# A change to a kernel

A Trainium2 kernel in raw Bass for eight cores. Each change is traced through the code before it is run; then its result is given, and at the end why.

## The inputs

From the reference program:

~~~python
D_MODEL = 1024
BATCH = 8
SEQ = 2048
DEPTH = 2
N_A_LAYERS = DEPTH // 2
N_B_LAYERS = DEPTH - N_A_LAYERS
HEAD_DIM = 64
RWKV_HEADS = D_MODEL // HEAD_DIM
DECAY_LORA = 64
AAA_LORA = 64
GATE_LORA = 160
ATTN_HEADS = D_MODEL // HEAD_DIM
KV_HEADS = 4
GROUP = ATTN_HEADS // KV_HEADS
WINDOW = 128
BLOCK = 128
D_FF = 2816
CONV_WIDTH = 3
RMS_EPS = 1e-6
GN_EPS = 64e-5
NEG_INF = -1e30
def setup_inputs(seed: int = 0) -> dict:
    key = jax.random.key(seed)
    ks = jax.random.split(key, 27)
    nrm = lambda k, shape, scale: jax.random.normal(k, shape, jnp.float32) * scale
    D, NA, NB = D_MODEL, N_A_LAYERS, N_B_LAYERS
    return {
        'x': nrm(ks[0], (BATCH, SEQ, D), 1.0),
        'norm_g': 1.0 + nrm(ks[1], (DEPTH, 4, D), 0.05),
        'mu': jax.random.uniform(ks[2], (NA, 6, D), jnp.float32),
        'w_rkv': nrm(ks[3], (NA, 3, D, D), D ** -0.5),
        'w_decay0': jax.random.uniform(ks[4], (NA, D), jnp.float32, -6.5, -1.5),
        'w_decay1': nrm(ks[5], (NA, D, DECAY_LORA), D ** -0.5),
        'w_decay2': nrm(ks[6], (NA, DECAY_LORA, D), 0.1 * DECAY_LORA ** -0.5),
        'a0': nrm(ks[7], (NA, D), 0.1),
        'a1': nrm(ks[8], (NA, D, AAA_LORA), D ** -0.5),
        'a2': nrm(ks[9], (NA, AAA_LORA, D), 0.5 * AAA_LORA ** -0.5),
        'g1': nrm(ks[10], (NA, D, GATE_LORA), D ** -0.5),
        'g2': nrm(ks[11], (NA, GATE_LORA, D), GATE_LORA ** -0.5),
        'k_k': 0.85 + nrm(ks[12], (NA, D), 0.05),
        'k_a': 1.0 + nrm(ks[13], (NA, D), 0.05),
        'r_k': nrm(ks[14], (NA, RWKV_HEADS, HEAD_DIM), 0.1),
        'gn_g': 1.0 + nrm(ks[15], (NA, D), 0.05),
        'gn_b': nrm(ks[16], (NA, D), 0.01),
        'w_o_rwkv': nrm(ks[17], (NA, D, D), D ** -0.5),
        'kv_g': 1.0 + nrm(ks[18], (D,), 0.05),
        'w_kv': nrm(ks[19], (D, 2 * KV_HEADS * HEAD_DIM), D ** -0.5),
        'w_q': nrm(ks[20], (NB, D, ATTN_HEADS * HEAD_DIM), D ** -0.5),
        'sinks': nrm(ks[21], (NB, ATTN_HEADS), 0.5),
        'w_o_attn': nrm(ks[22], (NB, ATTN_HEADS * HEAD_DIM, D), (ATTN_HEADS * HEAD_DIM) ** -0.5),
        'w_up': nrm(ks[23], (DEPTH, D, 2 * D_FF), D ** -0.5),
        'conv_w': nrm(ks[24], (DEPTH, CONV_WIDTH, 2 * D_FF), CONV_WIDTH ** -0.5),
        'conv_b': nrm(ks[25], (DEPTH, 2 * D_FF), 0.01),
        'w_down': nrm(ks[26], (DEPTH, D_FF, D), D_FF ** -0.5),
    }
~~~

## The kernel

This version passes the check below. Parts that the changes do not touch are left out, as marked.

~~~python
import numpy as np
import concourse.bass as bass
import concourse.mybir as mybir
from contextlib import ExitStack
from concourse.bass_utils import run_bass_kernel_spmd
F32 = mybir.dt.float32
BF16 = mybir.dt.bfloat16
AF = mybir.ActivationFunctionType
ALU = mybir.AluOpType
AX = mybir.AxisListType
T, D, DFF = 2048, 1024, 2816
NCST = 1352
# ... lines 13 to 19 left out
class Waits:
# ... lines 21 to 23 left out
    def wait_ge(self, sem, val):
        if self.done.get(id(sem), 0) < val:
            self.done[id(sem)] = val
            self.e.wait_ge(sem, val)
class KB:
    def __init__(self, nc, es, dram):
        self.nc, self.es, self.d = nc, es, dram
        self.arena = es.enter_context(nc.sbuf_tensor("arena", [128, ASZ // 4], F32))
        self.cst = es.enter_context(nc.sbuf_tensor("cst_sb", [128, NCST], F32))
# ... lines 33 to 41 left out
        self.ident = self.cst[:, 0:128]
# ... lines 43 to 45 left out
        self.blkf = self.cst[:, 512:640]
        self.eps_rms = self.cst[:, 1344:1345]
        self.eps_gn = self.cst[:, 1345:1346]
    def sem(self, name):
        if name not in self.sems:
            self.sems[name] = self.es.enter_context(self.nc.semaphore(name))
        return self.sems[name]
# ... lines 53 to 67 left out
    def bank(self, b, lo=0, hi=512):
        return self.pp[b // 2][:, (b % 2) * 512 + lo: (b % 2) * 512 + hi]
# ... lines 70 to 76 left out
    def run(self, pe=None, act=None, dve=None, pool=None, sp=None):
        with self.nc.Block() as block:
            if pe is not None:
                @block.tensor
                def _(e):
                    self.wpe.e = e
                    pe(e, self.wpe)
            if act is not None:
                @block.scalar
                def _(e):
                    self.wact.e = e
                    act(e, self.wact)
            if dve is not None:
                @block.vector
                def _(e):
                    self.wdve.e = e
                    dve(e, self.wdve)
            if pool is not None:
                @block.gpsimd
                def _(e):
                    self.wpool.e = e
                    pool(e, self.wpool)
            if sp is not None:
                @block.sync
                def _(e):
# ... lines 102 to 105 left out
def setup(k):
    d = k.d
    d_cst, v_set = k.sem("d_cst"), k.sem("v_set")
    def sp(e, w):
        e.dma_start(out=k.cst[:], in_=d["cst"][:, :]).then_inc(d_cst, 16)
        e.dma_start(out=k.par[:, 0:NPAR], in_=d["par"][:, :]).then_inc(d_cst, 16)
    def dve(e, w):
        w.wait_ge(d_cst, 32)
        e.tensor_copy(k.cstb[:], k.cst[:])
        e.tensor_scalar(k.par[:, NPAR:NPAR + 48], k.par[:, 64:112], -1.0, 1.0, ALU.mult, ALU.add)
        e.tensor_scalar(k.par[:, NPAR + 48:NPAR + 64], k.par[:, 112:128], 0.5, None, ALU.mult)
        e.tensor_scalar(k.par[:, NPAR + 64:NPAR + 72], k.par[:, 136:144], -2.0, 2.0, ALU.mult, ALU.add)
# ... lines 118 to 121 left out
def load_x(k, src, inst):
    k.wreset()
    xin = [k.walloc(D, F32) for _ in range(2)]
    d_xin = [k.sem("d_xin0"), k.sem("d_xin1")]
    p_lx, v_lx, a_lx = k.sem("p_lx"), k.sem("v_lx"), k.sem("a_lx")
# ... lines 127 to 133 left out
    def pe(e, w):
        for tt in range(16):
            n = base + tt
            w.wait_ge(d_xin[tt % 2], 16 * (n // 2 + 1))
            for half in range(2):
                w.wait_ge(v_lx if half == 0 else a_lx, n)
                for j in range(4):
                    c = half * 4 + j
                    ins = e.transpose(k.bank(6 + half, j * 128, (j + 1) * 128), xin[tt % 2][:, c * 128:(c + 1) * 128], k.ident)
# ... lines 143 to 149 left out
    def act(e, w):
        for tt in range(16):
            n = base + tt
            w.wait_ge(p_lx, 2 * n + 2)
            e.activation(k.xT[:, 4:8, tt * 128:(tt + 1) * 128],
                         k.bank(7).rearrange("p (c t) -> p c t", c=4), AF.Copy).then_inc(a_lx, 1)
    k.run(sp=sp, pe=pe, dve=dve, act=act)
def store_x(k, dst):
    k.wreset()
    xo = [k.walloc(D, F32) for _ in range(2)]
    d_xo = [k.sem("d_xo0"), k.sem("d_xo1")]
    p_sx, v_sx, a_sx = k.sem("p_sx"), k.sem("v_sx"), k.sem("a_sx")
    def pe(e, w):
        for tt in range(16):
            for half in range(2):
                w.wait_ge(v_sx if half == 0 else a_sx, tt)
                for j in range(4):
                    c = half * 4 + j
                    ins = e.transpose(k.bank(6 + half, j * 128, (j + 1) * 128), k.xT[:, c, tt * 128:(tt + 1) * 128], k.ident)
# ... lines 169 to 175 left out
    def act(e, w):
        for tt in range(16):
# ... lines 178 to 180 left out
            e.activation(xo[tt % 2][:, 512:1024], k.bank(7), AF.Copy).then_inc(a_sx, 1)
# ... lines 182 to 189 left out
def prenorm(k, gvec, tmp_off, inst):
# ... lines 191 to 194 left out
    a_sq, p_ss, a_rt, v_rs, v_h, g_h0 = (k.sem(n) for n in ("a_sq", "p_ss", "a_rt", "v_rs", "v_h", "g_h0"))
# ... lines 196 to 200 left out
    def act(e, w):
        for tg in range(4):
# ... lines 203 to 209 left out
            e.activation(t1, k.bank(7), AF.Sqrt, bias=k.eps_rms, scale=1.0 / D).then_inc(a_rt, 1)
    def pe(e, w):
        for tg in range(4):
# ... lines 213 to 218 left out
        for tg in range(4):
# ... lines 220 to 228 left out
class PostNorm:
    def __init__(self, k, off, gvec, inst):
# ... lines 231 to 236 left out
        self.p_pr, self.v_po, self.a_ps, self.p_ps, self.a_pt, self.v_pr, self.g_pm, self.v_px = (
            k.sem(n) for n in ("p_pr", "v_po", "a_ps", "p_ps", "a_pt", "v_pr", "g_pm", "v_px"))
# ... lines 239 to 251 left out
    def dve(self, e, w, tg):
# ... lines 253 to 258 left out
        for oc in range(8):
            w.wait_ge(self.g_pm, 8 * P + oc + 1)
            x = k.xT[:, oc, tg * 512:(tg + 1) * 512]
            e.scalar_tensor_tensor(x, self.o[:, oc, :], k.pcol(self.gvec, oc), x, ALU.mult, ALU.add).then_inc(self.v_px, 1)
        w.wait_ge(self.v_px, 8 * P + 8)
    def act(self, e, w, tg):
# ... lines 265 to 271 left out
        e.activation(self.t, k.bank(7), AF.Sqrt, bias=k.eps_rms, scale=1.0 / D).then_inc(self.a_pt, 1)
# ... lines 273 to 278 left out
def lora_weights(k, raw, la, lb, wd2a2, g2w, sel):
    d = k.d
    d_lw, g_lw = k.sem("d_lw"), k.sem("g_lw")
    def pool(e, w):
# ... lines 283 to 285 left out
        e.dma_start(out=wd2a2[0:64, :], in_=d["w_decay2"][:, :]).then_inc(d_lw, 16)
        e.dma_start(out=wd2a2[64:128, :], in_=d["a2"][:, :]).then_inc(d_lw, 16)
        e.dma_start(out=g2w[:, 0, :], in_=d["g2"][0:128, :]).then_inc(d_lw, 16)
        e.dma_start(out=g2w[0:32, 1, :], in_=d["g2"][128:160, :]).then_inc(d_lw, 16)
        e.dma_start(out=sel[0:8], in_=d["sel"][:, :].rearrange("r (b m) -> r b m", b=4)).then_inc(d_lw, 16)
# ... lines 291 to 299 left out
def rwkv(k):
    d, hT = k.d, k.hT
    k.zT = hT
    k.wreset(OFF_X)
    A = lambda n, dt: k.walloc(n, dt, OFF_H)
    la = A(8 * 288, BF16).rearrange("p (k f) -> p k f", k=8)
# ... lines 306 to 313 stand in the diff
    Tp = [A(512, BF16).rearrange("p (n s) -> p n s", n=8) for _ in range(2)]
    Sf = A(512, F32).rearrange("p (c i) -> p c i", c=8)
    Sb = [A(512, BF16).rearrange("p (c i) -> p c i", c=8) for _ in range(2)]
    St = A(128, F32).rearrange("p (c i) -> p c i", c=2)
    Wb = A(128, BF16).rearrange("p (c i) -> p c i", c=2)
    Ub = A(128, BF16).rearrange("p (c i) -> p c i", c=2)
    y = A(512, F32)
    ysq = A(512, BF16)
    d8 = A(8, F32)
    e8 = A(8, F32)
    rd8 = A(8, F32)
    rs8 = A(8, F32)
    rsT = A(128, F32)
# ... lines 327 to 333 stand in the diff
    mix = [A(8 * 512, BF16).rearrange("p (k t) -> p k t", k=8) for _ in range(3)]
    tok = [A(1536, BF16).rearrange("p (x n i) -> p x n i", x=3, n=8) for _ in range(5)]
    ab = [A(1024, BF16).rearrange("p (n t) -> p n t", n=8) for _ in range(4)]
    ak = [A(1024, BF16).rearrange("p (n t) -> p n t", n=8) for _ in range(4)]
    Tf = [A(512, BF16).rearrange("p (n t) -> p n t", n=8) for _ in range(4)]
    gq = A(6 * 512, BF16).rearrange("p (g t) -> p g t", g=6)
    Bz = A(6 * 512, F32).rearrange("p (g t) -> p g t", g=6)
    th = A(1024, F32)
    cum = A(512, F32)
    t3 = A(8 * 65, F32).rearrange("p (n t) -> p n t", n=8)
    t2 = A(512, F32)
    kksq = A(512, BF16)
# ... lines 346 to 351 stand in the diff
    scm = A(512, BF16)
    rdT = A(128, F32)
    raw = k.bf(OFF_Z, 8 * 288).rearrange("p (k f) -> p k f", k=8)
    lora_weights(k, raw, la, lb, wd2a2, g2w, sel)
    hs = [slice(0, 64), slice(64, 128)]
    CS = [slice(n * 64, (n + 1) * 64) for n in range(8)]
    abm = k.cstb[:, 128:256].unsqueeze(1).to_broadcast([128, 8, 128])
    akm = k.cstb[:, 256:384].unsqueeze(1).to_broadcast([128, 8, 128])
    mnm = k.cstb[:, 384:448].unsqueeze(1).to_broadcast([128, 8, 64])
    cen = k.cstb[:, 448:512]
    id64 = k.cstb[:, 1280:1344]
# ... lines 363 to 368 stand in the diff
    w0h, a0h, two_m, rkh, gng8 = (lambda c, v=v: dcol(v, c) for v in range(5))
    eight = lambda ap: ap.rearrange("p (n t) -> p n t", n=8)
    NU = 32
    SLOTS = range(-1, NU + 2)
# ... lines 373 to 380 stand in the diff
    p_vt, a_vt, p_bk, a_bk = (k.sem(n) for n in ("p_vt", "a_vt", "p_bk", "a_bk"))
    p_ab, v_ab, p_mn, v_mn, p_ak, v_ak, g_T0, p_X, a_X, p_T, v_T = (
        k.sem(n) for n in ("p_ab", "v_ab", "p_mn", "v_mn", "p_ak", "v_ak", "g_T0", "p_X", "a_X", "p_T", "v_T"))
    g_cm, g_S0, p_W, a_W, p_U, a_U, p_S, v_St, v_Sb, g_Sf, p_Y = (
        k.sem(n) for n in ("g_cm", "g_S0", "p_W", "a_W", "p_U", "a_U", "p_S", "v_St", "v_Sb", "g_Sf", "p_Y"))
    a_y, p_var, v_e8, g_rs, p_rT, a_rT, p_rs, v_t, g_z1, g_z = (k.sem(n) for n in ("a_y", "p_var", "v_e8", "g_rs", "p_rT", "a_rT", "p_rs", "v_t", "g_z1", "g_z"))
    def chain_done(group):
        return 8 * (group + 1)
    def pe(e, w):
        def proj(bk, i, v):
# ... lines 391 to 401 stand in the diff
                for kk in range(8):
                    e.matmul(out, la[:, kk, lo:hi], hT[:, kk, cur], start=kk == 0, stop=False)
                for kk in range(8):
                    ins = e.matmul(out, lb[:, kk, lo:hi], hT[:, kk, prev], start=False, stop=kk == 7)
                ins.then_inc(p_lo, 1)
        def logits(v):
            tg, c = v // 8, v % 8
            cf = slice(c * 128, (c + 1) * 128)
# ... lines 410 to 419 stand in the diff
            proj(7, 1, v).then_inc(p_k, 1)
        def receptance(v):
            w.wait_ge(a_th, v + 1)
            proj(6, 0, v).then_inc(p_r, 1)
        def key_norm(v):
            w.wait_ge(a_kk, 2 * v + 1)
            w.wait_ge(a_th, v + 1)
            for tb in range(4):
                ins = e.matmul(k.bank(5, 2 * tb, 2 * tb + 2), kksq[:, tb * 128:(tb + 1) * 128], hsel, start=True, stop=True)
            ins.then_inc(p_n8, 1)
        def key_turn(v):
            w.wait_ge(v_rd8, v + 1)
            e.transpose(k.bank(5, 128, 256)[0:8, :], rd8, k.ident).then_inc(p_dT, 1)
        def key_scale(v):
            w.wait_ge(a_dT, v + 1)
            for tb in range(4):
                ins = e.matmul(k.bank(5, tb * 128, (tb + 1) * 128), sel[0:8, tb, :], rdT[0:8, :], start=True, stop=True)
            ins.then_inc(p_d, 1)
        def value(v):
            w.wait_ge(v_bt, v + 1)
# ... lines 440 to 450 stand in the diff
            e.matmul(k.bank(6), k.blkb, rkr, start=True, stop=True).then_inc(p_bo, 1)
        def value_tokens(v):
            w.wait_ge(a_v, v + 1)
            for n in range(8):
                for h in range(2):
                    ins = e.matmul(k.bank(5)[hs[h], CS[n]], vfm[v % 2][hs[h], CS[n]], cen[hs[h], :], start=True, stop=True)
            ins.then_inc(p_vt, 1)
        def key_tokens(v):
            w.wait_ge(v_B, v + 1)
            w.wait_ge(v_bt, v + 1)
            w.wait_ge(g_kt, v + 1)
# ... lines 462 to 467 left out
        def matrices_b(u):
            b, r = bt[u % 2], ar[u % 5]
            w.wait_ge(v_bt, u + 1)
# ... lines 471 to 482 left out
        def matrices_k(u):
            w.wait_ge(g_kt, u + 1)
# ... lines 485 to 515 left out
        def step_w(s):
            q = s // 8
            if s % 8 == 0:
                w.wait_ge(v_ak, 2 * q + 2)
                w.wait_ge(a_vt, 2 * q + 2)
                w.wait_ge(a_bk, 2 * q + 2)
                w.wait_ge(v_T, 5 * (2 * q + 2))
                w.wait_ge(g_S0, 1)
            w.wait_ge(v_Sb, s)
            for j, u, n, c in units_of(s):
                for h in range(2):
                    out = BD[hs[h], j * 64:(j + 1) * 64]
                    e.matmul(out, ak[u % 4][hs[h], n, 0:64], tok[u % 5][hs[h], 0, n, :], start=True, stop=False)
                    ins = e.matmul(out, ar[u % 5][hs[h], n, 0, :], Sb[n % 2][hs[h], c, :], start=False, stop=True)
            ins.then_inc(p_W, 1)
        def step_u(s):
            w.wait_ge(a_W, s + 1)
            for j, u, n, c in units_of(s):
                for h in range(2):
                    ins = e.matmul(BD[hs[h], 128 + j * 64:128 + (j + 1) * 64], Tf[u % 4][hs[h], n, :], Wb[hs[h], j, :], start=True, stop=True)
            ins.then_inc(p_U, 1)
        def step_s(s):
            w.wait_ge(a_U, s + 1)
            for j, u, n, c in units_of(s):
                for h in range(2):
                    out = BD[hs[h], 256 + j * 64:256 + (j + 1) * 64]
# ... lines 542 to 548 stand in the diff
                    e.matmul(out, Sb[n % 2][hs[h], c, :], ar[u % 5][hs[h], n, 1, :], start=True, stop=False)
# ... lines 550 to 591 stand in the diff
            if a:
                gate(v)
                key_scale(v)
            if ch: step_w(s + 2)
            if b: level(u, 4)
            if ch: step_u(s + 2)
            if a: value(v)
            if b: level(u, 5)
            if ch: step_s(s + 2)
            if a: bonus(v)
            if ch: step_w(s + 3)
            if b: level(u, 6)
            if ch: step_u(s + 3)
            if a:
# ... lines 606 to 628 stand in the diff
            w.wait_ge(v_sc, v)
            w.wait_ge(v_m, v)
# ... lines 631 to 640 stand in the diff
            w.wait_ge(v_sc, v + 1)
            w.wait_ge(g_kt, v)
            w.wait_ge(g_kb, v)
            w.wait_ge(g_A, v)
            w.wait_ge(v_r, v)
            w.wait_ge(g_pc, v)
            e.activation(t3[:, :, 1:65], eight(cum), AF.Exp, scale=-0.5 * C0)
            e.activation(t2, cum, AF.Exp, bias=mln2, scale=0.5 * C0).then_inc(a_ex, 1)
        def key_turn(v):
            w.wait_ge(p_dT, v + 1)
# ... lines 651 to 657 stand in the diff
            w.wait_ge(v_bv, v - 1)
            e.activation(vfm[v % 2], k.bank(5), AF.Copy).then_inc(a_v, 1)
        def gate(v):
            g = v // 2
            w.wait_ge(p_g, v + 1)
            w.wait_ge(g_z, 2 * (g - 3) + 2)
            e.activation(gq[:, (g % 3) * 2 + v % 2, :], k.bank(7), AF.Identity, scale=gng8(v % 8)).then_inc(a_g, 1)
        def value_tokens(v):
            w.wait_ge(p_vt, v + 1)
            w.wait_ge(p_Y, chain_done((v - 5) // 2))
            e.activation(tok[v % 5][:, 0], eight(k.bank(5)), AF.Copy).then_inc(a_vt, 1)
        def key_tokens(v):
            w.wait_ge(p_bk, v + 1)
            e.activation(tok[v % 5][:, 1:3], k.bankb(7).rearrange("p (x n i) -> p x n i", x=2, n=8), AF.Copy).then_inc(a_bk, 1)
        def powers(u, s):
            w.wait_ge(p_X, 5 * u + s)
            if s < 5:
                e.activation(XX[s % 2].rearrange("p x n s -> p (x n s)"), AB[:, :], AF.Copy).then_inc(a_X, 1)
            else:
                e.activation(XX[s % 2][:, 1], eight(AB[:, 512:1024]), AF.Copy).then_inc(a_X, 1)
        def step_w(s):
            w.wait_ge(p_W, s + 1)
            e.activation(Wb.rearrange("p c i -> p (c i)"), BD[:, 0:128], AF.Copy, scale=-1.0).then_inc(a_W, 1)
        def step_u(s):
            w.wait_ge(p_U, s + 1)
            w.wait_ge(p_Y, s)
            e.activation(Ub.rearrange("p c i -> p (c i)"), BD[:, 128:256], AF.Copy).then_inc(a_U, 1)
        def output(m):
            w.wait_ge(p_Y, 4 * m + 4)
            w.wait_ge(p_var, m)
# ... lines 688 to 707 stand in the diff
            if b: powers(u, 3)
            if a:
                key_turn(v)
                gate(v)
            if ch: step_w(s + 2)
            if b: powers(u, 4)
            if ch: step_u(s + 2)
            if a: value(v)
            if b: powers(u, 5)
            if ch:
                step_w(s + 3)
                step_u(s + 3)
            if a:
# ... lines 721 to 737 stand in the diff
            for kk in range(8):
                if kk + 1 < 8:
                    w.wait_ge(v_mix, 8 * tg + kk)
                    delta(kk + 1)
                w.wait_ge(v_xx, 8 * tg + kk + 1)
                for i, mu in enumerate((0, 2, 3)):
# ... lines 744 to 750 stand in the diff
            e.tensor_scalar(rmb, th[:, 512:1024], k.pcol(17, v % 8), two_m(v % 8), ALU.mult, ALU.add).then_inc(v_m, 1)
        def key(v):
            w.wait_ge(v_m, v + 1)
            w.wait_ge(p_k, v + 1)
            w.wait_ge(a_kk, 2 * v + 2)
            w.wait_ge(g_kt, v)
            w.wait_ge(v_rkr, v)
            e.tensor_tensor(k2, k.bank(7), rmb, ALU.mult).then_inc(v_k2, 1)
        def key_norm(v):
            w.wait_ge(p_n8, v + 1)
            w.wait_ge(v_rd8, v)
            e.tensor_scalar(d8, k.bank(5, 0, 8), 1e-24, None, ALU.max).then_inc(v_d8, 1)
            w.wait_ge(v_d8, v + 1)
            w.wait_ge(p_dT, v)
            e.reciprocal(rd8, d8).then_inc(v_rd8, 1)
        def key_scale(v):
            w.wait_ge(p_d, v + 1)
            w.wait_ge(g_kb, v + 1)
            w.wait_ge(p_bk, v - 1)
            e.tensor_tensor(bt[v % 2], k.bank(5), kkn, ALU.mult).then_inc(v_bt, 1)
        def receptance(v):
            w.wait_ge(p_r, v + 1)
            w.wait_ge(a_ex, v + 1)
            w.wait_ge(p_Y, chain_done((v - 5) // 2))
            e.tensor_tensor(ar[v % 5][:, :, 1, :], eight(k.bank(6)), t3[:, :, 1:65], ALU.mult).then_inc(v_r, 1)
            w.wait_ge(v_k2, v + 1)
            w.wait_ge(p_bo, v)
            e.scalar_tensor_tensor(rkr, k.bank(6), rkh(v % 8), k2, ALU.mult, ALU.mult).then_inc(v_rkr, 1)
        def bonus(v):
# ... lines 780 to 787 left out
            e.scalar_tensor_tensor(Bz[:, (g % 3) * 2 + v % 2, :], rmb, k.pcol(20, v % 8), k.bank(7), ALU.add, ALU.mult).then_inc(v_B, 1)
# ... lines 789 to 797 left out
        def factor(u, s):
# ... lines 799 to 805 left out
            e.tensor_tensor(out, eight(BC), Tp[s % 2], ALU.add).then_inc(v_T, 1)
        def step_s(s):
            q, n = s // 8, s % 8
            c = (2 * q) % 8
            w.wait_ge(p_S, s + 1)
            w.wait_ge(g_Sf, s)
            w.wait_ge(v_Sb, s)
            e.tensor_tensor(St, BD[:, 256:384].rearrange("p (c i) -> p c i", c=2), Sf[:, c:c + 2, :], ALU.add).then_inc(v_St, 1)
            w.wait_ge(v_St, s + 1)
            w.wait_ge(p_Y, s)
            w.wait_ge(g_pc, 2 * q + 2)
            e.tensor_tensor(Sb[(n + 1) % 2][:, c:c + 2, :], St, pcs[:, q % 3, :, n:n + 1].to_broadcast([128, 2, 64]), ALU.mult).then_inc(v_Sb, 1)
# ... lines 818 to 842 stand in the diff
            if a: receptance(v)
            if ch: step_s(s + 1)
            if a: key_scale(v)
            if b:
                factor(u, 4)
                factor(u, 5)
            if ch: step_s(s + 2)
# ... lines 850 to 855 stand in the diff
        def weights(v):
            w.wait_ge(p_v, v - 1)
            e.dma_start(out=wr[v % 2].rearrange("p i k f -> p (i k f)"), in_=d["w_rkv"][v % 8, :, :]).then_inc(d_wr[v % 2], 16)
        def one(u):
# ... lines 860 to 868 stand in the diff
            w.wait_ge(g_Sf, 8 * (g - 3) + 8)
            w.wait_ge(v_Sb, 8 * (g - 3) + 8)
            e.tensor_copy(pcs[:, g % 3, v % 2, :], t3[:, :, 64]).then_inc(g_pc, 1)
        def products(v):
            w.wait_ge(a_kk, 2 * v + 2)
# ... lines 874 to 880 stand in the diff
            w.wait_ge(p_bk, v - 1)
            w.wait_ge(p_ak, v - 1)
            e.tensor_tensor(kt[v % 2], k2, t2, ALU.mult).then_inc(g_kt, 1)
            w.wait_ge(g_kka, v + 1)
            e.tensor_tensor(kkn, kkn, t2, ALU.mult).then_inc(g_kb, 1)
        def variance(m):
            w.wait_ge(v_e8, m + 1)
            w.wait_ge(p_rT, m)
            e.tensor_tensor(rs8, e8, mhalf, ALU.pow).then_inc(g_rs, 1)
        def step_s(s):
            q, n = s // 8, s % 8
            c = (2 * q) % 8
            w.wait_ge(v_St, s + 1)
            w.wait_ge(g_pc, 2 * q + 2)
            e.tensor_tensor(Sf[:, c:c + 2, :], St, pcs[:, q % 3, :, n:n + 1].to_broadcast([128, 2, 64]), ALU.mult).then_inc(g_Sf, 1)
        def output(m):
            q = m // 2
            c, g = (2 * q) % 8, (q % 3) * 2
            ts = slice((m % 2) * 256, (m % 2 + 1) * 256)
            tb = (q // 4) * 512 + (m % 2) * 256
            yv = y.rearrange("p (c t) -> p c t", c=2)
            w.wait_ge(v_t, m + 1)
            w.wait_ge(a_g, 2 * q + 2)
            e.tensor_tensor(yv, yv, gq[:, g:g + 2, ts], ALU.mult).then_inc(g_z1, 1)
            w.wait_ge(g_z1, m + 1)
            w.wait_ge(v_B, 2 * q + 2)
            w.wait_ge(v_mix, 8 * (q // 4) + 8)
            w.wait_ge(p_lo, 3 * (q // 4) + 3)
            e.tensor_tensor(k.zT[:, c:c + 2, tb:tb + 256], yv, Bz[:, g:g + 2, ts], ALU.add).then_inc(g_z, 1)
# ... lines 910 to 913 left out
        e.memset(Sf, 0.0)
        e.memset(Sb[0], 0.0).then_inc(g_S0, 1)
        w.wait_ge(g_S0, 1)
        weights(0)
        for u in SLOTS:
# ... lines 919 to 929 stand in the diff
            if ch:
                step_s(s + 1)
                step_s(s + 2)
                step_s(s + 3)
        variance(NU - 1)
        output(NU - 1)
        w.wait_ge(g_z, NU)
    k.run(pe=pe, act=act, dve=dve, pool=pool)
def rwkv_out(k, x_src):
# ... lines 939 to 942 left out
    d_wo = k.sem("d_wo")
    def pool(e, w):
        e.dma_start(out=wo, in_=rows(k.d["w_o_rwkv"][:, :])).then_inc(d_wo, 16)
        for tg in range(4):
# ... lines 947 to 949 left out
        for tg in range(4):
            pn.pe(e, w, wo, k.zT[:, :, tg * 512:(tg + 1) * 512], tg)
    def act(e, w):
        for tg in range(4):
            pn.act(e, w, tg)
    def dve(e, w):
        for tg in range(4):
            pn.dve(e, w, tg)
    k.run(pe=pe, act=act, dve=dve, pool=pool)
def ffn(k, l):
# ... lines 960 to 964 left out
    wdn = [k.walloc(22 * 128, BF16).rearrange("p (k f) -> p k f", k=22) for _ in range(2)]
    TOP = k.wtop
    cw = lambda kk, ch: k.par[:, 176 + (l * 3 + kk) * 44 + ch: 176 + (l * 3 + kk) * 44 + ch + 1]
    cb = lambda ch: k.par[:, 440 + l * 44 + ch: 440 + l * 44 + ch + 1]
# ... lines 969 to 973 left out
def ffn_up(k, l, hf, G, halo, wdn, cw, cb):
    d, hT = k.d, k.hT
    NW, PF = 8, 5
    wup = [k.walloc(8 * 128, BF16).rearrange("p (k f) -> p k f", k=8) for _ in range(NW)]
    cv = [k.walloc(1024, F32) for _ in range(4)]
    ga = [k.walloc(1024, F32) for _ in range(2)]
    d_wup = [k.sem("d_wup%d" % i) for i in range(NW)]
    d_wdn = [k.sem("d_wdn0"), k.sem("d_wdn1")]
    p_up, a_cv, v_c1, v_c2, v_c3, v_cv, a_ge, g_G = (
        k.sem(n) for n in ("p_up", "a_cv", "v_c1", "v_c2", "v_c3", "v_cv", "a_ge", "g_G"))
# ... lines 984 to 986 left out
    def pool(e, w):
        def load(n):
            N = inst * 44 + n
# ... lines 990 to 1004 left out
    def pe(e, w):
        for n in range(44):
            N = inst * 44 + n
# ... lines 1008 to 1016 left out
    def act(e, w):
        for n in range(44):
            N, i, ch = inst * 44 + n, n // 2, chan(n)
# ... lines 1020 to 1024 left out
            e.activation(cv[n % 4], banks(n), AF.Identity, bias=cb(ch), scale=cw(2, ch)).then_inc(a_cv, 1)
# ... lines 1026 to 1029 left out
    def dve(e, w):
        for n in range(44):
            N, ch, C, ps = inst * 44 + n, chan(n), cv[n % 4], banks(n)
            w.wait_ge(a_cv, N + 1)
            e.scalar_tensor_tensor(C[:, 1:1024], ps[:, 0:1023], cw(1, ch), C[:, 1:1024], ALU.mult, ALU.add).then_inc(v_c1, 1)
            w.wait_ge(v_c1, N + 1)
            ins = e.scalar_tensor_tensor(C[:, 2:1024], ps[:, 0:1022], cw(0, ch), C[:, 2:1024], ALU.mult, ALU.add)
            if hf == 0:
                e.tensor_copy(halo[:, ch, :], ps[:, 1022:1024]).then_inc(v_cv, 1)
            else:
# ... lines 1040 to 1042 left out
                e.scalar_tensor_tensor(C[:, 0:2], halo[:, ch, :], cw(0, ch), C[:, 0:2], ALU.mult, ALU.add).then_inc(v_c3, 1)
                w.wait_ge(v_c3, m + 1)
                e.scalar_tensor_tensor(C[:, 0:1], halo[:, ch, 1:2], cw(1, ch), C[:, 0:1], ALU.mult, ALU.add).then_inc(v_cv, 1)
        w.wait_ge(v_cv, inst * 44 + 44)
    k.run(pe=pe, act=act, dve=dve, pool=pool)
def ffn_down(k, l, hf, G, wdn):
    d = k.d
    o_sb = k.walloc(8 * 1024, F32).rearrange("p (c t) -> p c t", c=8)
    osq = [k.walloc(512, BF16) for _ in range(4)]
    pn_t = k.walloc(1024, F32)
    pn_r = k.walloc(1024, F32)
    d_wdn = [k.sem("d_wdn0"), k.sem("d_wdn1")]
    p_dn, v_do, a_dq, p_ds, a_dt, v_dr, g_dm, v_dx = (
        k.sem(n) for n in ("p_dn", "v_do", "a_dq", "p_ds", "a_dt", "v_dr", "g_dm", "v_dx"))
# ... lines 1057 to 1088 left out
    def act(e, w):
# ... lines 1090 to 1096 left out
        for g in range(2):
            w.wait_ge(p_ds, 2 * (base + 7) + g + 1)
            e.activation(pn_t[:, g * 512:(g + 1) * 512], k.bank(6 + g), AF.Sqrt, bias=k.eps_rms, scale=1.0 / D).then_inc(a_dt, 1)
    def dve(e, w):
# ... lines 1101 to 1104 left out
        for g in range(2):
# ... lines 1106 to 1109 left out
            for oc in range(8):
                x = k.xT[:, oc, tg * 512:(tg + 1) * 512]
                w.wait_ge(g_dm, 8 * f + oc + 1)
                e.scalar_tensor_tensor(x, o_sb[:, oc, gs], k.pcol(gvec, oc), x, ALU.mult, ALU.add).then_inc(v_dx, 1)
        w.wait_ge(v_dx, 8 * (2 * inst + 2))
    k.run(pe=pe, act=act, dve=dve, pool=pool)
def shared_kv(k):
# ... lines 1117 to 1123 left out
    d_wkv, g_wkd, p_kv, v_kv, a_kv = (k.sem(n) for n in ("d_wkv", "g_wkd", "p_kv", "v_kv", "a_kv"))
# ... lines 1125 to 1130 left out
    def pe(e, w):
        w.wait_ge(g_wkd, 1)
        for j in range(32):
            kvh, tg, tb = j // 4, j % 4, j - 16
# ... lines 1135 to 1139 left out
            for kk in range(8):
                if j < 16:
                    ins = e.matmul(k.bank(j % 4), wkd[:, kk, kvh, :], hT[:, kk, 1 + tg * 512: 1 + (tg + 1) * 512], start=kk == 0, stop=kk == 7)
                else:
                    ins = e.matmul(k.bank(4 + j % 4, 0, 256), hT[:, kk, 1 + tb * 128: 1 + (tb + 1) * 128], wkv[:, kk, 256:512],
# ... lines 1145 to 1154 left out
    def act(e, w):
        for j in range(1, 32, 2):
            w.wait_ge(p_kv, j + 1)
            if j < 16:
                e.activation(k.kT[:, j // 4, (j % 4) * 512:(j % 4 + 1) * 512], k.bank(j % 4), AF.Copy).then_inc(a_kv, 1)
            else:
                e.activation(k.vtok[:, j - 16, :], k.bank(4 + j % 4, 0, 256), AF.Copy).then_inc(a_kv, 1)
        w.wait_ge(a_kv, 16)
    k.run(pe=pe, act=act, dve=dve, pool=pool)
def queries(k, qT, wo, wq):
    d, hT = k.d, k.hT
    d_woa, d_wq, p_q, v_q, a_q = k.sem("d_woa"), [k.sem("d_wq0"), k.sem("d_wq1")], k.sem("p_q"), k.sem("v_q"), k.sem("a_q")
# ... lines 1167 to 1190 left out
    def act(e, w):
        for j in range(1, 32, 2):
            w.wait_ge(p_q, j + 1)
            e.activation(qT[:, j // 4, (j % 4) * 512:(j % 4 + 1) * 512], k.bank(j % 8), AF.Copy).then_inc(a_q, 1)
        w.wait_ge(a_q, 16)
    k.run(pe=pe, act=act, dve=dve, pool=pool)
def attn(k):
# ... lines 1198 to 1202 left out
    wq = [k.walloc(8 * 128, BF16).rearrange("p (k f) -> p k f", k=8) for _ in range(2)]
# ... lines 1204 to 1206 left out
    ssb = [k.walloc(260, F32) for _ in range(ND)]
    Pb = [k.walloc(260, BF16) for _ in range(ND)]
    PT = [k.walloc(256, BF16).rearrange("p (j q) -> p j q", j=2) for _ in range(ND)]
    sm = [k.walloc(8, F32) for _ in range(ND)]
    otok = [k.walloc(1024, BF16) for _ in range(2)]
    oT = k.walloc(8 * 512, BF16).rearrange("p (c t) -> p c t", c=8)
    pn = PostNorm(k, OFF_H, 5, 1)
    amask, amask0 = k.cst[:, 768:1024], k.cst[:, 1024:1280]
    sinks = k.par[:, 528:544]
    NU = 256
    d_woa, p_sc, v_sc2, g_sk, v_mx, a_P, v_rd, p_PT, a_PT, p_o, v_o, p_oT, a_oT = (
        k.sem(n) for n in ("d_woa", "p_sc", "v_sc2", "g_sk", "v_mx", "a_P", "v_rd", "p_PT", "a_PT", "p_o", "v_o", "p_oT", "a_oT"))
    def pe(e, w):
# ... lines 1220 to 1246 left out
        def tail(b):
            w.wait_ge(v_o, 16 * (b + 1))
            w.wait_ge(a_PT, min(16 * (b + 1) + 1, NU))
# ... lines 1250 to 1254 left out
            if b % 4 == 3:
                w.wait_ge(a_oT, 2 * (b + 1))
                w.wait_ge(v_sc2, min(16 * (b + 1) + 2, NU))
                pn.pe(e, w, wo, oT, b // 4)
        w.wait_ge(d_woa, 16)
        for step in range(NU + 2):
            if step < NU:
                scores(step)
            if 0 <= step - 1 < NU:
# ... lines 1264 to 1268 left out
    def dve(e, w):
        for step in range(NU + 2):
            if step < NU:
# ... lines 1272 to 1276 left out
                e.scalar_tensor_tensor(ssb[u][:, 0:256], k.bank(i % 4, 0, 256), 0.125, amask0 if b == 0 else amask,
                                       ALU.mult, ALU.add).then_inc(v_sc2, 1)
# ... lines 1279 to 1281 left out
            if 0 <= step - 1 < NU:
# ... lines 1283 to 1296 left out
    def act(e, w):
        for step in range(NU + 2):
            if 0 <= step - 1 < NU:
# ... lines 1300 to 1305 left out
                e.activation(Pb[u][:, 0:257], ssb[u][:, 0:257], AF.Exp, bias=sm[u][:, 1:2], accum_out=sm[u][:, 2:3]).then_inc(a_P, 1)
# ... lines 1307 to 1309 left out
                e.activation(PT[u], k.bankb(4 + i % 2, 0, 256).rearrange("p (j q) -> p j q", j=2), AF.Copy).then_inc(a_PT, 1)
            if step >= 2 and (step - 2) % 16 == 15:
# ... lines 1312 to 1314 left out
                for half in range(2):
                    w.wait_ge(p_oT, 2 * b + half + 1)
                    e.activation(oT[:, half * 4:(half + 1) * 4, (b % 4) * 128:(b % 4 + 1) * 128],
                                 k.bankb(4 + half, 0, 512).rearrange("p (c t) -> p c t", c=4), AF.Copy).then_inc(a_oT, 1)
                if b % 4 == 3:
                    pn.act(e, w, b // 4)
    def pool(e, w):
        for step in range(NU + 2):
            if step < NU:
# ... lines 1324 to 1330 left out
def build():
# ... lines 1332 to 1335 left out
    din("x", [T, D]); din("cst", [128, NCST]); din("par", [128, NPAR]); din("sel", [8, 512])
# ... lines 1337 to 1400 left out
def kernel(**inputs):
# ... lines 1402 to 1405 left out
    cst = make_consts()
    par = make_par(inp)
    shared = {
        "cst": cst, "par": par, "sel": make_sel(),
# ... lines 1410 to 1421 left out
~~~

## The check

Each version is built for the chip and then run in the instruction-level simulator with its race detector on. The run must end, and the outputs must be finite and agree with the reference within bounds. A version can fail by a data race, a semaphore race, a deadlock, NaN or inf, wrong values, a read of memory that it has not written, or a refusal by the build. The simulator fills memory that was never written with NaN and refuses most reads of bytes that still belong to an earlier tile.

## Change 1, to the kernel above

~~~diff
--- before.py
+++ after.py
@@ -306,8 +306,8 @@
     lb = A(8 * 288, BF16).rearrange("p (k f) -> p k f", k=8)
     wd2a2 = A(1024, BF16)
     g2w = A(2 * 1024, BF16).rearrange("p (c f) -> p c f", c=2)
-    wa = A(512, BF16)
-    sg = A(2 * 512, BF16).rearrange("p (c t) -> p c t", c=2)
+    wa = [A(512, BF16) for _ in range(2)]
+    sg = [A(2 * 512, BF16).rearrange("p (c t) -> p c t", c=2) for _ in range(2)]
     wr = [A(24 * 128, BF16).rearrange("p (i k f) -> p i k f", i=3, k=8) for _ in range(2)]
     XX = [A(1024, BF16).rearrange("p (x n s) -> p x n s", x=2, n=8) for _ in range(2)]
     XT0 = A(512, BF16).rearrange("p (n s) -> p n s", n=8)
@@ -327,7 +327,6 @@
     sel = A(512, F32).rearrange("p (b m) -> p b m", b=4)
     pcs = A(48, F32).rearrange("p (g j n) -> p g j n", g=3, j=2)
     ar = [A(1024, BF16).rearrange("p (n w t) -> p n w t", n=8, w=2) for _ in range(5)]
-    xx = [A(512, F32) for _ in range(2)]
     bt = [A(512, BF16) for _ in range(2)]
     k.wreset(OFF_Z)
     A = lambda n, dt: k.walloc(n, dt, ASZ)
@@ -346,6 +345,7 @@
     rmb = A(512, F32)
     kkn = A(512, F32)
     k2 = A(512, F32)
+    xx = [kkn, k2]
     vfm = [A(512, BF16) for _ in range(2)]
     rkr = A(512, BF16)
     kt = [A(512, BF16) for _ in range(2)]
@@ -363,6 +363,7 @@
     id64b = id64.unsqueeze(1).to_broadcast([128, 8, 64])
     hsel = k.blkb[:, 0:128:64]
     mhalf = k.cst[:, 1346:1347].to_broadcast([128, 8])
+    one_col = k.cst[:, 640:641]
     mln2 = k.cst[:, 1347:1348]
     eps64 = float(64 * 64e-5)
     dcol = lambda v, c: k.par[:, NPAR + 48 + 8 * v + c: NPAR + 49 + 8 * v + c]
@@ -373,8 +374,8 @@
     AB = k.pp[0]
     BC, BD, BE = k.bank(2), k.bank(3), k.bank(4)
     d_wr = [k.sem("d_wr0"), k.sem("d_wr1")]
-    p_lo, a_lo, v_sg, v_xx, v_mix = (k.sem(n) for n in ("p_lo", "a_lo", "v_sg", "v_xx", "v_mix"))
-    p_wa, a_th, g_th, v_sc, a_ex, g_pc = (k.sem(n) for n in ("p_wa", "a_th", "g_th", "v_sc", "a_ex", "g_pc"))
+    p_lo, a_lo, v_xx, v_mix = (k.sem(n) for n in ("p_lo", "a_lo", "v_xx", "v_mix"))
+    p_wa, a_th, a_t1, v_sc, a_ex, g_pc = (k.sem(n) for n in ("p_wa", "a_th", "a_t1", "v_sc", "a_ex", "g_pc"))
     p_k, a_kk, p_n8, v_d8, v_rd8, p_dT, a_dT, p_d, v_m, v_k2 = (k.sem(n) for n in ("p_k", "a_kk", "p_n8", "v_d8", "v_rd8", "p_dT", "a_dT", "p_d", "v_m", "v_k2"))
     g_A, g_kka, g_kb, v_bt, g_kt, p_r, v_r, v_rkr = (k.sem(n) for n in ("g_A", "g_kka", "g_kb", "v_bt", "g_kt", "p_r", "v_r", "v_rkr"))
     p_v, a_v, p_g, a_g, p_bo, v_bv, v_B = (k.sem(n) for n in ("p_v", "a_v", "p_g", "a_g", "p_bo", "v_bv", "v_B"))
@@ -391,11 +392,10 @@
             for kk in range(8):
                 ins = e.matmul(k.bank(bk), wr[v % 2][:, i, kk, :], mix[i][:, kk, :], start=kk == 0, stop=kk == 7)
             return ins
-        def hidden(tg, v, u):
+        def hidden(tg, v):
             cur, prev = slice(1 + tg * 512, 513 + tg * 512), slice(tg * 512, tg * 512 + 512)
             w.wait_ge(a_vt, v)
             w.wait_ge(v_bv, v)
-            w.wait_ge(v_t, u - 2)
             w.wait_ge(a_bk, v)
             for bk, lo, hi in ((5, 0, 128), (6, 128, 256), (7, 256, 288)):
                 out = k.bank(bk)[0:hi - lo, :]
@@ -410,10 +410,9 @@
             w.wait_ge(a_vt, v)
             w.wait_ge(a_lo, 3 * tg + 3)
             w.wait_ge(v_bv, v)
-            e.matmul(k.bank(5), wd2a2[0:64, cf], wa[0:64, :], start=True, stop=True)
-            e.matmul(k.bank(6), wd2a2[64:128, cf], wa[64:128, :], start=True, stop=True).then_inc(p_wa, 1)
-        def key(v, u):
-            w.wait_ge(v_t, u - 2)
+            e.matmul(k.bank(5), wd2a2[0:64, cf], wa[tg % 2][0:64, :], start=True, stop=True)
+            e.matmul(k.bank(6), wd2a2[64:128, cf], wa[tg % 2][64:128, :], start=True, stop=True).then_inc(p_wa, 1)
+        def key(v):
             w.wait_ge(v_mix, 8 * (v // 8) + 8)
             w.wait_ge(d_wr[v % 2], 16 * (v // 2 + 1))
             w.wait_ge(a_bk, v)
@@ -440,11 +439,10 @@
             proj(5, 2, v).then_inc(p_v, 1)
         def gate(v):
             cf = slice((v % 8) * 128, (v % 8 + 1) * 128)
-            w.wait_ge(v_sg, v // 8 + 1)
             w.wait_ge(v_k2, v + 1)
             w.wait_ge(a_kk, 2 * v + 2)
-            e.matmul(k.bank(7), g2w[:, 0, cf], sg[:, 0, :], start=True, stop=False)
-            e.matmul(k.bank(7), g2w[0:32, 1, cf], sg[0:32, 1, :], start=False, stop=True).then_inc(p_g, 1)
+            e.matmul(k.bank(7), g2w[:, 0, cf], sg[v // 8 % 2][:, 0, :], start=True, stop=False)
+            e.matmul(k.bank(7), g2w[0:32, 1, cf], sg[v // 8 % 2][0:32, 1, :], start=False, stop=True).then_inc(p_g, 1)
         def bonus(v):
             w.wait_ge(v_rkr, v + 1)
             w.wait_ge(v_r, v + 1)
@@ -542,7 +540,7 @@
                     e.matmul(out, tok[u % 5][hs[h], 1, n, :], Ub[hs[h], j, :], start=True, stop=False)
                     ins = e.matmul(out, tok[u % 5][hs[h], 2, n, :], tok[u % 5][hs[h], 0, n, :], start=False, stop=True)
             ins.then_inc(p_S, 1)
-            w.wait_ge(a_y, s // 4)
+            w.wait_ge(v_t, s // 4)
             for j, u, n, c in units_of(s):
                 for h in range(2):
                     out = BE[hs[h], j * 256 + (n % 4) * 64:j * 256 + (n % 4 + 1) * 64]
@@ -550,42 +548,40 @@
                     e.matmul(out, Ub[hs[h], j, :], ab[u % 4][hs[h], n, 64:128], start=False, stop=False)
                     ins = e.matmul(out, tok[u % 5][hs[h], 0, n, :], ak[u % 4][hs[h], n, 64:128], start=False, stop=True)
             ins.then_inc(p_Y, 1)
-        def variance(m, v):
+        def variance(m):
             w.wait_ge(a_y, m + 1)
-            w.wait_ge(a_bk, min(v, NU))
             for tb in range(4):
-                ins = e.matmul(k.bank(7, 2 * tb, 2 * tb + 2), ysq[:, tb * 128:(tb + 1) * 128], hsel, start=True, stop=True)
+                ins = e.matmul(k.bank(4, 2 * tb, 2 * tb + 2), ysq[:, tb * 128:(tb + 1) * 128], hsel, start=True, stop=True)
             ins.then_inc(p_var, 1)
         def output_turn(m):
             w.wait_ge(g_rs, m + 1)
-            e.transpose(k.bank(7, 128, 256)[0:8, :], rs8, k.ident).then_inc(p_rT, 1)
+            e.transpose(k.bank(4, 128, 256)[0:8, :], rs8, k.ident).then_inc(p_rT, 1)
         def output_scale(m):
             w.wait_ge(a_rT, m + 1)
             for tb in range(4):
-                ins = e.matmul(k.bank(7, tb * 128, (tb + 1) * 128), sel[0:8, tb, :], rsT[0:8, :], start=True, stop=True)
+                ins = e.matmul(k.bank(4, tb * 128, (tb + 1) * 128), sel[0:8, tb, :], rsT[0:8, :], start=True, stop=True)
             ins.then_inc(p_rs, 1)
+        hidden(0, 0)
         for u in SLOTS:
             v, b, a, ch = u + 1, 0 <= u < NU, u + 1 < NU, u >= 2
             s = 4 * (u - 2)
             if b: matrices_b(u)
-            if u >= 3: variance(u - 3, v)
+            if a: logits(v)
             if ch: step_w(s)
+            if a: key(v)
+            if u >= 3: variance(u - 3)
             if b: matrices_k(u)
-            if a and v % 8 > 0: logits(v)
+            if ch: step_u(s)
             if u >= 3: output_turn(u - 3)
-            if ch: step_u(s)
             if b: level(u, 1)
+            if a: receptance(v)
             if u >= 3: output_scale(u - 3)
-            if a and v % 8 == 0:
-                hidden(v // 8, v, u)
-                logits(v)
-            if ch: step_s(s)
-            if a: key(v, u)
-            if ch: step_w(s + 1)
+            if ch:
+                step_s(s)
+                step_w(s + 1)
             if b: level(u, 2)
-            if a: receptance(v)
+            if a: key_norm(v)
             if ch: step_u(s + 1)
-            if a: key_norm(v)
             if b: level(u, 3)
             if a: key_turn(v)
             if ch: step_s(s + 1)
@@ -606,23 +602,21 @@
                 value_tokens(v)
                 key_tokens(v)
             if ch: step_s(s + 3)
-        variance(NU - 1, NU)
+            if a and v % 8 == 7 and v < 31: hidden(v // 8 + 1, v + 1)
+        variance(NU - 1)
         output_turn(NU - 1)
         output_scale(NU - 1)
     def act(e, w):
-        def hidden(tg, v):
-            w.wait_ge(p_wa, v)
+        def hidden(tg):
+            w.wait_ge(p_wa, 8 * (tg - 1))
+            w.wait_ge(p_g, 8 * (tg - 1))
             w.wait_ge(p_lo, 3 * tg + 1)
-            e.activation(wa[0:64, :], k.bank(5)[0:64, :], AF.Tanh)
-            e.activation(wa[64:128, :], k.bank(5)[64:128, :], AF.Copy).then_inc(a_lo, 1)
-            w.wait_ge(v_sc, v)
-            w.wait_ge(v_m, v)
-            w.wait_ge(g_kka, v)
+            e.activation(wa[tg % 2][0:64, :], k.bank(5)[0:64, :], AF.Tanh)
+            e.activation(wa[tg % 2][64:128, :], k.bank(5)[64:128, :], AF.Copy).then_inc(a_lo, 1)
             w.wait_ge(p_lo, 3 * tg + 2)
-            e.activation(th[:, 0:512], k.bank(6), AF.Tanh, scale=0.5).then_inc(a_lo, 1)
+            e.activation(sg[tg % 2][:, 0, :], k.bank(6), AF.Sigmoid).then_inc(a_lo, 1)
             w.wait_ge(p_lo, 3 * tg + 3)
-            e.activation(th[0:32, 512:1024], k.bank(7)[0:32, :], AF.Tanh, scale=0.5).then_inc(a_lo, 1)
-            w.wait_ge(v_sg, tg + 1)
+            e.activation(sg[tg % 2][0:32, 1, :], k.bank(7)[0:32, :], AF.Sigmoid).then_inc(a_lo, 1)
         def rates(v):
             c = v % 8
             w.wait_ge(p_wa, v + 1)
@@ -631,10 +625,13 @@
             w.wait_ge(g_kka, v)
             e.activation(th[:, 0:512], k.bank(5), AF.Tanh, bias=w0h(c), scale=0.5)
             e.activation(th[:, 512:1024], k.bank(6), AF.Tanh, bias=a0h(c), scale=0.5).then_inc(a_th, 1)
+            w.wait_ge(a_th, v + 1)
+            e.activation(th, th, AF.Identity, bias=one_col).then_inc(a_t1, 1)
         def key_square(v):
             w.wait_ge(p_k, v + 1)
             w.wait_ge(p_n8, v)
             w.wait_ge(v_bt, v)
+            w.wait_ge(v_mix, 8 * (v // 8) + 8)
             e.activation(kksq, k.bank(7), AF.Square, scale=k.pcol(16, v % 8)).then_inc(a_kk, 1)
             e.activation(kkn, k.bank(7), AF.Identity, scale=k.pcol(16, v % 8)).then_inc(a_kk, 1)
         def decays(v):
@@ -651,7 +648,7 @@
             e.activation(rdT[0:8, :], k.bank(5, 128, 256)[0:8, :], AF.Copy).then_inc(a_dT, 1)
         def output_turn(m):
             w.wait_ge(p_rT, m + 1)
-            e.activation(rsT[0:8, :], k.bank(7, 128, 256)[0:8, :], AF.Copy).then_inc(a_rT, 1)
+            e.activation(rsT[0:8, :], k.bank(4, 128, 256)[0:8, :], AF.Copy).then_inc(a_rT, 1)
         def value(v):
             w.wait_ge(p_v, v + 1)
             w.wait_ge(p_vt, v - 1)
@@ -688,20 +685,17 @@
             w.wait_ge(g_z, m)
             e.activation(y, BE, AF.Copy)
             e.activation(ysq, BE, AF.Square).then_inc(a_y, 1)
+        hidden(0)
         for u in SLOTS:
             v, b, a, ch = u + 1, 0 <= u < NU, u + 1 < NU, u >= 2
             s = 4 * (u - 2)
+            if a: rates(v)
             if ch: step_w(s)
-            if a and v % 8 > 0: rates(v)
+            if a: key_square(v)
+            if ch: step_u(s)
             if u >= 3: output_turn(u - 3)
-            if ch: step_u(s)
+            if a: decays(v)
             if b: powers(u, 1)
-            if a and v % 8 == 0:
-                hidden(v // 8, v)
-                rates(v)
-            if a:
-                key_square(v)
-                decays(v)
             if ch: step_w(s + 1)
             if b: powers(u, 2)
             if ch: step_u(s + 1)
@@ -721,17 +715,16 @@
                 value_tokens(v)
                 key_tokens(v)
             if ch: output(u - 2)
+            if a and v % 8 == 7 and v < 31: hidden(v // 8 + 1)
         output_turn(NU - 1)
     def dve(e, w):
-        def hidden(tg):
-            w.wait_ge(a_lo, 3 * tg + 2)
-            w.wait_ge(p_g, 8 * tg)
-            e.tensor_scalar(sg[:, 0, :], th[:, 0:512], 1.0, 0.5, ALU.add, ALU.mult)
-            w.wait_ge(a_lo, 3 * tg + 3)
-            e.tensor_scalar(sg[0:32, 1, :], th[0:32, 512:1024], 1.0, 0.5, ALU.add, ALU.mult).then_inc(v_sg, 1)
         def mixed(tg):
             cur, prev = slice(1 + tg * 512, 513 + tg * 512), slice(tg * 512, tg * 512 + 512)
             w.wait_ge(p_v, 8 * tg)
+            w.wait_ge(g_kb, 8 * tg)
+            w.wait_ge(g_kt, 8 * tg)
+            w.wait_ge(v_bt, 8 * tg)
+            w.wait_ge(v_rkr, 8 * tg)
             def delta(kk):
                 e.tensor_tensor(xx[kk % 2], hT[:, kk, prev], hT[:, kk, cur], ALU.subtract).then_inc(v_xx, 1)
             delta(0)
@@ -744,7 +737,7 @@
                     ins = e.scalar_tensor_tensor(mix[i][:, kk, :], xx[kk % 2], k.pcol(8 + mu, kk), hT[:, kk, cur], ALU.mult, ALU.add)
                 ins.then_inc(v_mix, 1)
         def scan(v):
-            w.wait_ge(g_th, v + 1)
+            w.wait_ge(a_t1, v + 1)
             w.wait_ge(a_ex, v)
             e.tensor_tensor_scan(cum, scm, th[:, 0:512], 0.0, ALU.mult, ALU.add).then_inc(v_sc, 1)
             w.wait_ge(v_B, v)
@@ -818,25 +811,23 @@
         def variance(m):
             w.wait_ge(p_var, m + 1)
             w.wait_ge(g_rs, m)
-            e.tensor_scalar(e8, k.bank(7, 0, 8), eps64, None, ALU.add).then_inc(v_e8, 1)
+            e.tensor_scalar(e8, k.bank(4, 0, 8), eps64, None, ALU.add).then_inc(v_e8, 1)
         def normalise(m):
             w.wait_ge(p_rs, m + 1)
             w.wait_ge(a_y, m + 1)
-            e.tensor_tensor(y, k.bank(7), y, ALU.mult).then_inc(v_t, 1)
+            e.tensor_tensor(y, k.bank(4), y, ALU.mult).then_inc(v_t, 1)
+        mixed(0)
         for u in SLOTS:
             v, b, a, ch = u + 1, 0 <= u < NU, u + 1 < NU, u >= 2
             s = 4 * (u - 2)
             if b: matrices_b(u)
             if u >= 3: variance(u - 3)
             if b: matrices_k(u)
-            if a and v % 8 > 0: scan(v)
+            if a:
+                scan(v)
+                key(v)
             if u >= 3: normalise(u - 3)
-            if a and v % 8 == 0:
-                hidden(v // 8)
-                mixed(v // 8)
-                scan(v)
             if ch: step_s(s)
-            if a: key(v)
             if b: factor(u, 2)
             if a: key_norm(v)
             if b: factor(u, 3)
@@ -850,6 +841,7 @@
             if a: bonus(v)
             if b: factor(u, 6)
             if ch: step_s(s + 3)
+            if a and v % 8 == 7 and v < 31: mixed(v // 8 + 1)
         variance(NU - 1)
         normalise(NU - 1)
     def pool(e, w):
@@ -860,9 +852,6 @@
             w.wait_ge(v_ab, u + 1)
             w.wait_ge(p_T, 5 * u)
             e.tensor_tensor(Tp[0], ab[u % 4][:, :, 0:64], id64b, ALU.add).then_inc(g_T0, 1)
-        def rates(v):
-            w.wait_ge(a_th, v + 1)
-            e.tensor_scalar(th, th, 1.0, None, ALU.add).then_inc(g_th, 1)
         def chunk_decay(v):
             g = v // 2
             w.wait_ge(a_ex, v + 1)
@@ -874,7 +863,7 @@
             w.wait_ge(a_ex, v + 1)
             w.wait_ge(p_Y, chain_done((v - 5) // 2))
             e.tensor_tensor(ar[v % 5][:, :, 0, :], eight(kkn), t3[:, :, 0:64], ALU.mult).then_inc(g_A, 1)
-            w.wait_ge(g_th, v + 1)
+            w.wait_ge(a_t1, v + 1)
             w.wait_ge(g_A, v + 1)
             e.tensor_tensor(kkn, kkn, th[:, 512:1024], ALU.mult).then_inc(g_kka, 1)
             w.wait_ge(v_k2, v + 1)
@@ -919,11 +908,10 @@
             v, b, a, ch = u + 1, 0 <= u < NU, u + 1 < NU, u >= 2
             s = 4 * (u - 2)
             if u + 2 < NU: weights(u + 2)
+            if b: one(u)
             if u >= 3: variance(u - 3)
-            if b: one(u)
-            if a: rates(v)
+            if u >= 3: output(u - 3)
             if ch: step_s(s)
-            if u >= 3: output(u - 3)
             if a:
                 chunk_decay(v)
                 products(v)
~~~

### Trace

1. Hunks in order.
 - Buffers: `wa` and `sg` become two-slot lists. `xx` leaves the OFF_X region and becomes `[kkn, k2]`. `one_col = k.cst[:, 640:641]` is new.
 - Semaphores: `v_sg` and `g_th` go; `a_t1` comes.
 - PE: `hidden` and `key` lose `v_t` waits; `logits` and `gate` index slots by tg % 2; `step_s` waits `v_t` instead of `a_y`; variance, turn and scale move from bank 7 to bank 4. `hidden(0, 0)` runs before the loop and later calls at a slot's end.
 - ACT: `hidden` writes `sg` by Sigmoid; `rates` adds an in-place +1 on `th`; `key_square` waits `v_mix`; calls are reordered.
 - DVE: `hidden` is gone; `mixed` gains four waits and runs a slot early; `scan` waits `a_t1`; `key` moves up; statistics are read from bank 4.
 - Pool: `rates` is gone; `output` moves before `step_s(s)`, and `one` before `variance`.

2. Space. In the OFF_X region `wa` adds 1024 bytes and `sg` adds 2048, while `xx` gives back 4096, so the region shrinks by 1024 bytes. The OFF_Z region does not grow, since `xx` is only names. Types agree: `kkn` and `k2` are `A(512, F32)`, as the old `xx` was.

3. Slots of `wa` and `sg`. ACT `hidden(tg)` waits `p_wa` and `p_g` at 8*(tg-1).
 - tg=0 gives -8, which `wait_ge` skips; slot 0 is fresh. tg=1 gives 0; slot 1 is fresh.
 - tg=2, called at v=15, waits for 8: logits and gates 0..7, the readers of slot 0, have finished. tg=3 waits for 16, covering slot 1's readers 8..15.
 - The reader side: `logits(v)` waits `a_lo, 3*tg+3`, which follows all four writes. `gate(v)` has lost `v_sg`, but comes later on the same PE queue than `logits(v)`, which held the queue until those writes finished. Closed.

4. Banks 5, 6 and 7 under the early `hidden`. At v=7 PE calls `hidden(1, 8)`, waiting `a_vt` 8, `v_bv` 8 and `a_bk` 8. These are the reads of value_tokens(7), bonus(7) and key_tokens(7), all issued earlier in that slot by ACT and DVE. ACT then reads the banks, and next slot's `logits(8)` waits `a_lo` 6 before overwriting 5 and 6; `key(8)`, which writes 7, follows it. No bank has two engines in it.
 `key(v)` without `v_t`: bank 7's last reader is now key_tokens(v-1), covered by `a_bk, v`; bonus(v-1)'s DVE read is before it, since PE `key_tokens` waits `v_B`.

5. Bank 4, the new home of the statistics. The Trainium skill's PSUM page makes two engines in one bank × quadrant an error even at disjoint columns, so each hand-over is checked for m=0, slot u=3.
 - ACT `output(0)` in slot 2 waits `p_Y` 4, reads BE twice, and increments `a_y` to 1.
 - PE `variance(0)` waits `a_y` 1, writes columns 0..7, `p_var` 1. DVE reads them, `v_e8` 1. Pool makes `rs8`, `g_rs` 1.
 - PE `output_turn` waits `g_rs` 1, thus after DVE's read; it writes 128..255. ACT reads after `p_rT`, `a_rT` 1. PE `output_scale` waits that and writes all 512 columns. DVE `normalise` reads after `p_rs`, `v_t` 1.
 - PE `step_s(4)` waits `v_t, s // 4` = 1 before its first BE matmul.
 Could `first_mm` of the statistics clear bits of a live Y sum? Y for m was evacuated before `variance(m)`, and the next Y starts after `v_t`, each region with `start=True`. The same page's accumulation rule is kept. The tail for m=31 has no later Y.

6. Order cycles around step 5. Slot u=3, s=4.
 - PE: matrices_b, logits(4), step_w(4), key(4), variance(0), matrices_k, step_u(4), output_turn(0), level 1, receptance(4), output_scale(0), step_s(4).
 - ACT: rates(4), step_w(4), key_square(4), step_u(4), output_turn(0), decays(4), powers 1.
 - DVE: matrices_b, variance(0), matrices_k, scan(4), key(4), normalise(0), step_s(4).
 - Pool: weights(5), one(3), variance(0), output(0), step_s(4).
 `key_square(4)` needs `p_k` 5, issued before PE `step_u(4)`; good, because ACT `step_u` comes after it. DVE `variance(0)` needs `p_var` 1, before PE `matrices_k`, whose result DVE wants next. DVE `key(4)` needs `a_kk` 10 from key_square, which needs only this slot's PE key. ACT `output_turn(0)` needs PE's turn, needing Pool's variance; Pool's preceding `one(3)` needs `v_ab` 4, from DVE's first call. `decays(4)` needs `v_sc` 5, which DVE gives after `a_t1` 5 from ACT's first call. Pool `output(0)` needs `v_t` 1; normalise needs `p_rs` 1, and PE reaches it through receptance (`a_th` 5). Pool `step_s(4)` then needs `v_St` 5, from DVE after normalise. No cycle appears in the printed waits; internals of `level` are left out, but its place relative to `step_w(s+1)` is kept.

7. ACT `output(u-2)` at the slot's end waits `g_z, m`. At u=3, m=1, g_z 1 comes from Pool `output(0)` in this slot. It also waits `p_var` 1, so `ysq` is free. `y` passes ACT, DVE, Pool, then back through `g_z`. Closed. ACT `gate(4)` waits `g_z` 2*(2-3)+2 = 0; at v=6 it is 2, needing output(1), made in slot 4, before slot 5. Closed.

8. `xx` over `kkn` and `k2`, the riskiest alias. `mixed(1)` at the end of slot v=7 waits `p_v`, `g_kb`, `g_kt`, `v_bt`, `v_rkr` all at 8.
 - Readers of `kkn`: Pool g_A, g_kka, g_kb in sequence, then DVE `key_scale` (`v_bt`). All ended.
 - Readers of `k2`: Pool's kt (`g_kt`) and DVE's rkr (`v_rkr`). All ended.
 - Next writers: ACT `key_square(8)` waits `v_mix` 16, the end of all eight uses. DVE `key(8)` waits `p_k` 9, and PE `key(8)` waits `v_mix` 16.
 - Inside `mixed`, `delta(kk+1)` waits `v_mix, 8*tg+kk`, so a slot is rewritten only after its previous product.
 Pool reaches g_kb(7) without anything after DVE's `mixed`, so no hang. `mixed(0)` has zero waits; `raw` at OFF_Z was used in an earlier Block.

9. Does the early read of `hT` meet the writes of `zT`, the same memory? Group 0 outputs write columns 0..511. `mixed(1)` and `hidden(1)` read from `prev` = 512 upward. Group 1 outputs write 512..1023 after `v_mix` 16 and `p_lo` 6. Ordered. `mix` is rewritten after `p_v` 8, value(7) being the last projection of that group.

10. `th` and the +1. The in-place Identity waits `a_th, v+1`; earlier readers finished by the `v_sc`, `v_m`, `g_kka` waits at v in `rates`. Readers now wait `a_t1`: `scan` and Pool's g_kka. `rmb` is read from `th` later in `scan`, behind the same wait. PE's use of `a_th` frees banks 5 and 6 only, which the added op does not touch. A [128,1] fp32 bias is legal for ScalarE.
 Is column 640 one? `make_consts` is left out. Columns 640..767 lie between `blkf` and the mask, and the RMS sums divide by D in `scale=1.0 / D`, consistent with an all-ones matrix there; this stays unproved.

11. Values: Sigmoid(x) equals 0.5*(tanh(x/2)+1), the old pair. The skill's ScalarE page lists Sigmoid as a function, and rounding to bf16 is as before.

12. Ends: `v < 31` stops hidden and mixed at groups 1, 2, 3, on PE, ACT and DVE alike. All removed semaphores lost both their increments and their waits in the printed text.

13. Weighing: no fault was found. The riskiest new access is DVE's `xx` writes over `kkn` and `k2`, closed by the `g_kb`, `g_kt`, `v_bt`, `v_rkr` waits and by `key_square`'s `v_mix` wait. The residue is the unseen column 640 and the left-out bodies. The forecast is a pass.

Verdict before the run: it passes the check (chance of passing: 83 in 100).

### Result

The version failed with a data race.

~~~text
RaceCondition: Single-core race (core 0)
READ(arena) without proper synchronization with prior op WRITE(arena) which is Pool instruction #27, but this READ is only synchronized with Pool instructions through #26.
Prior Instruction I-23293 :  PL Memset out=[dt.bfloat16@arena_set+99936:[[100832, 128], [1, 512]]] mode=Const constant=16256  update:S[g_cm]++1
Current Instruction I-20344 : DVE TensorScalarPtr out=[dt.float32@arena_set+45344:[[50416, 128], [1, 512]]] in=[dt.bfloat16@arena_set+99936:[[100832, 128], [1, 512]], 0, dt.float32@arena_set+44320:[[50416, 128], [1, 512]]] op0=AluOpType.mult reverse0=False op1=AluOpType.add reverse1=False apply_transpose=False is_tensor_scalar_addr=False is_scalar_tensor_tensor=True is_tensor_tensor_scan=True negate_second_output=False  update:S[v_sc]++1
~~~

## Trying a fix

Pool's memset of 512 bf16 ones at element 99936 is the prior write, Pool instruction #27, with `update:S[g_cm]++1`. The current instruction is the DVE scan of `scan(v)`, `update:S[v_sc]++1`; its first input at 99936 is `scm`, and its Pool ordering ends at #26. Before the change `scan` waited `g_th, v + 1`, an increment of Pool's `rates`, which stood in the slot loop behind all memsets. The change moved the +1 to ACT and replaced that wait by `a_t1`, which for the first scan orders nothing of Pool in this Block; `mixed(0)` has only zero waits. The memset of `scm` lies in left-out lines, likely just before `e.memset(Sf, 0.0)`, perhaps followed by a second write to `scm`. `scan` needs an increment behind all of them: `g_S0`, on the last setup memset, serves, whereas `g_cm` might cover only the first. The printed readers show no other loss with `g_th`.

~~~diff
--- before.py
+++ after.py
@@ -738,4 +738,5 @@
                 ins.then_inc(v_mix, 1)
         def scan(v):
+            w.wait_ge(g_S0, 1)
             w.wait_ge(a_t1, v + 1)
             w.wait_ge(a_ex, v)
~~~

`g_S0` reaches 1 only when Pool's last setup memset completes, so the scan follows the writes of `scm`. Pool sets it before `weights(0)` and, on the printed lines, without any wait on DVE, so no cycle appears; later calls skip the wait. The remaining risk is a second fault hidden by this one: the early `mixed`, the aliases of `xx`, bank 4, or column 640, which is not printed. None was found. Chance of passing: 82 in 100.

The patched version passed the check.

The run confirms that ordering `scan` behind `g_S0` closes the race, and shows no second fault; the patched version was not run on a chip. It cures the fault, and only the first scan gives up running ahead of Pool's setup. The same wait before `mixed(0)` would also do, holding more. The cause's "`mixed(0)` has only zero waits" is too broad: inside it DVE waits its own `v_xx` and `v_mix` from 1 up. Where the `scm` memset stands was a guess at left-out lines.

## Why change 1 failed

The rule is that a read on one engine must be ordered after the write of the same bytes on another. Before the change the scan's read of `scm` was protected by `g_th`: Pool raised it after `w.wait_ge(g_S0, 1)` on its own queue. The GPSIMD page of the Trainium skill has an instruction complete only when all eight cores have finished, each taking up the next after its share of the last.

The overview page calls unsynced access a real hazard, so a chip is exposed too. With all of `mixed(0)` ahead of the scan on DVE, a stale read is unlikely there (not run).

The trace in hindsight. Step 10 went wrong. It wrote "Readers now wait `a_t1`: `scan` and Pool's g_kka" and judged the swap from `g_th` to `a_t1` by `th` alone. The scan's other input, `scm`, was never asked about. Step 12, "All removed semaphores lost both their increments and their waits", counted pairs but did not ask what else the removed wait ordered.

The printed code pointed to it, though the memset itself is in lines left out. `scm = A(512, BF16)` is work memory that somebody must fill; the name `g_cm` stands beside `g_S0` with the Pool prefix; and no printed DVE line waits for `g_cm`. Following `scan(0)` back through `a_t1`, `p_wa`, `a_lo` and `p_lo` meets no Pool work of this Block in the printed lines, while `d_wr`, issued after `g_S0`, is waited on only later, in PE `key`.

Step 10's doubt about column 640 is removed by the patched version, which keeps `one_col` and passes.

To carry over. When work moves to another engine and its semaphore is replaced, list every operand of each instruction behind the old wait, constants filled once included, and find what orders each one's writer on the first trip.
